# A change to a kernel

A Trainium2 kernel in raw Bass. Each change is traced through the code before it is run; then its result is given, and at the end why.

## The inputs

From the reference program:

~~~python
D_MODEL = 1024
BATCH = 1
SEQ = 512
DEPTH = 2
HEAD_DIM = 64
A_HEADS = 6
A_PATTERNS = ((128, 1), (512, 4), (2048, 16))
B_HEADS = 6
C_Q_HEADS = 6
C_KV_HEADS = 2
C_GROUP = C_Q_HEADS // C_KV_HEADS
C_WINDOW = 128
N_BRANCHES = 3
A_WIDTH = A_HEADS * HEAD_DIM
B_WIDTH = B_HEADS * HEAD_DIM
C_Q_WIDTH = C_Q_HEADS * HEAD_DIM
C_KV_WIDTH = C_KV_HEADS * HEAD_DIM
IN_SIZES = (A_WIDTH, A_WIDTH, A_WIDTH, B_WIDTH, B_WIDTH, B_WIDTH, B_HEADS,
            C_Q_WIDTH, C_KV_WIDTH, C_KV_WIDTH, N_BRANCHES * D_MODEL)
IN_COLS = sum(IN_SIZES)
BLOCK = 128
ROPE_THETA = 10000.0
RMS_EPS = 1e-6
NEG_INF = -1e30
PEER_HEADS = 8
PEER_DK = 256
PEER_DK_HALF = PEER_DK // 2
N_KEYS = 128
N_EXPERTS = N_KEYS * N_KEYS
PEER_TOPK = 16
PEER_CHUNK = 128
kernel_name = "hybrid_dilated_fox_swasink_peer"
_drawn_inputs = setup_inputs
def setup_inputs(seed: int = 0) -> dict:
    key = jax.random.key(seed)
    ks = jax.random.split(key, 18)
    f32 = jnp.float32
    def nrm(k, shape, scale):
        return jax.random.normal(k, shape, f32) * scale
    return {
        "x": nrm(ks[0], (BATCH, SEQ, D_MODEL), 1.0),
        "positions": jnp.broadcast_to(jnp.arange(SEQ, dtype=jnp.int32), (BATCH, SEQ)),
        "norm1_g": 1.0 + nrm(ks[1], (DEPTH, D_MODEL), 0.05),
        "w_in": nrm(ks[2], (DEPTH, D_MODEL, IN_COLS), D_MODEL ** -0.5),
        "b_forget": 2.0 + nrm(ks[3], (DEPTH, B_HEADS), 0.5),
        "sinks": nrm(ks[4], (DEPTH, C_Q_HEADS), 0.5),
        "b_gate": nrm(ks[5], (DEPTH, N_BRANCHES, D_MODEL), 0.1),
        "w_br_a": nrm(ks[6], (DEPTH, A_WIDTH, D_MODEL), A_WIDTH ** -0.5),
        "w_br_b": nrm(ks[7], (DEPTH, B_WIDTH, D_MODEL), B_WIDTH ** -0.5),
        "w_br_c": nrm(ks[8], (DEPTH, C_Q_WIDTH, D_MODEL), C_Q_WIDTH ** -0.5),
        "w_out": nrm(ks[9], (DEPTH, D_MODEL, D_MODEL), D_MODEL ** -0.5),
        "norm2_g": 1.0 + nrm(ks[10], (DEPTH, D_MODEL), 0.05),
        "peer_wq": nrm(ks[11], (DEPTH, D_MODEL, PEER_HEADS * PEER_DK), D_MODEL ** -0.5),
        "peer_k1": nrm(ks[12], (DEPTH, N_KEYS, PEER_DK_HALF), PEER_DK_HALF ** -0.5),
        "peer_k2": nrm(ks[13], (DEPTH, N_KEYS, PEER_DK_HALF), PEER_DK_HALF ** -0.5),
        "peer_u": nrm(ks[14], (DEPTH, N_EXPERTS, D_MODEL), D_MODEL ** -0.5),
        "peer_v": nrm(ks[15], (DEPTH, N_EXPERTS, D_MODEL), PEER_HEADS ** -0.5),
        "final_g": 1.0 + nrm(ks[16], (D_MODEL,), 0.05),
    }
def setup_inputs(seed=0):
    import zlib
    import numpy as np
    out = dict(_drawn_inputs(seed))
    spreads = {}
    factors = {'sinks': 5.131}
    for name, (base, spread) in spreads.items():
        noise = np.random.default_rng([zlib.crc32(name.encode()), seed]).standard_normal(out[name].shape)
        drawn = base * np.exp(spread * noise) if base else spread * noise
        out[name] = __import__('jax').numpy.asarray(drawn.astype(out[name].dtype))
    for name, factor in factors.items():
        out[name] = (out[name] * factor).astype(out[name].dtype)
    return out
~~~

## The kernel

This version passes the check below. Parts that the changes do not touch are left out, as marked.

~~~python
from contextlib import ExitStack
import numpy as np
import concourse.bass as bass
from concourse import mybir
ALU = mybir.AluOpType
ACT = mybir.ActivationFunctionType
F32 = mybir.dt.float32
F32R = mybir.dt.float32r
I32 = mybir.dt.int32
U32 = mybir.dt.uint32
AX = mybir.AxisListType
P = 128
T, D = 512, 1024
NT, NK = T // P, D // P
DH = 64
HEADS = 6
HP = HEADS // 2
TOPK = 16
PH = 8
# ... lines 20 to 22 left out
CW = 2048
KV_CHUNKS, KV_COLS = 2, 4 * DH
PROJ_CHUNKS, PROJ_COLS = 4, 226
# ... lines 26 to 28 left out
C_ATT, C_MRG, C_OUT, C_WQ, C_U, C_V = KV_CHUNKS + HP * PROJ_CHUNKS, NK * 3, 4, PH, 64, 64
P_MRG = C_ATT // 2
P_OUT = P_MRG + C_MRG // 2
P_WQ = P_OUT + C_OUT // 2
P_U = P_WQ + C_WQ // 2
P_V = P_U + C_U // 2
PAIRS = P_V + C_V // 2
# ... lines 36 to 41 left out
NG = NU // NT
LB = (4, 5, 2, 3)
LS = len(LB)
# ... lines 45 to 58 stand in the diff
PI_PARTS = (6.28125, 0.00193500518798828125, TWO_PI - 6.28125 - 0.00193500518798828125)
PI_BELOW = float(np.nextafter(np.float32(np.pi), np.float32(0)))
def wait_alone(eng, sem, value, passed):
    eng.wait_ge(sem, value)
    eng.sem_inc(passed, 1)
class Count:
    def __init__(self, sem):
        self.sem, self.n = sem, 0
    def __call__(self, ins):
        ins.then_inc(self.sem, 1)
        self.n += 1
        return self.n
class Chain:
    def __init__(self, eng, sem, before, per, passed=None):
        self.eng, self.sem, self.before, self.per, self.n = eng, sem, before, per, 0
        self.passed = passed
    def __call__(self, ins):
        self.n += 1
        ins.then_inc(self.sem, 1)
        if self.passed:
            wait_alone(self.eng, self.sem, self.before + self.n, self.passed)
        else:
            self.eng.wait_ge(self.sem, self.before + self.n)
    def end(self):
        assert self.n == self.per, (self.n, self.per)
def bc(ap, axis, n):
    ap = ap.unsqueeze(axis)
    shape = list(ap.shape)
    shape[axis] = n
    return ap.broadcast_to(shape)
def blocks(br, qi):
# ... lines 90 to 97 stand in the diff
        def sem(name):
            return ctx.enter_context(nc.semaphore(name))
        ps = [ctx.enter_context(nc.psum_tensor(f"bank{i}", [P, T], F32)) for i in range(8)]
        h = sb("h", [P, NT, D])
        xT_hi, xT_lo = sb("xT_hi", [P, NK, T], F32R), sb("xT_lo", [P, NK, T], F32R)
        raw = [sb(f"raw{s}", [P, CW]) for s in range(2)]
        hi = [sb(f"hi{s}", [P, CW], F32R) for s in range(2)]
        lo = [sb(f"lo{s}", [P, CW], F32R) for s in range(2)]
        ident, iota = sb("ident_sb", [P, P]), sb("iota_sb", [P, P])
# ... lines 107 to 137 left out
        acc, part = sb("acc", [P, T], to=merge), sb("part", [P, T], to=merge)
        xs = sb("xs", [P, NT, D], to=merge)
        merge.close()
        mixer.close()
# ... lines 142 to 160 stand in the diff
        far_of = far_of.rearrange("p (x n) -> p x n", x=4)
        idx_t = sb("idx_t", [P, NT, 2, P], to=find)
# ... lines 163 to 177 stand in the diff
        zeros_ready, rows_zeroed = sem("zeros_ready"), sem("rows_zeroed")
        h_done, square_link, rstd_link, xs_done, x_ps, x_hi, x_lo = (
            sem(n) for n in ("h_done", "square_link", "rstd_link", "xs_done", "x_ps", "x_hi", "x_lo"))
        kv_ev, kv_link, kv_copied = sem("kv_ev"), sem("kv_link"), sem("kv_copied")
        proj_ev, rope_link, heads_ps, heads_act, heads_dve = (
            sem(n) for n in ("proj_ev", "rope_link", "heads_ps", "heads_act", "heads_dve"))
        f_ps, f_x, f_act, f_link, cum_hi, cum_lo = (
            sem(n) for n in ("f_ps", "f_x", "f_act", "f_link", "cum_hi", "cum_lo"))
        s_ps, mx_link, lg_done, ex_done, den_link, pn_done, tr_done, pt_done, pv_done, o_hi, o_lo = (
            sem(n) for n in ("s_ps", "mx_link", "lg_done", "ex_done", "den_link", "pn_done", "tr_done",
                             "pt_done", "pv_done", "o_hi", "o_lo"))
        sig_done, gated, acc_link, mg_hi_done, mg_lo_done, out_ps, out_added = (
            sem(n) for n in ("sig_done", "gated", "acc_link", "mg_hi_done", "mg_lo_done", "out_ps", "out_added"))
# ... lines 191 to 199 stand in the diff
        prod_done, w_hi_done, w_done, y_ps = (
            sem(n) for n in ("prod_done", "w_hi_done", "w_done", "y_ps"))
        final_in, out_ready, stored = sem("final_in"), sem("out_ready"), sem("stored")
        CR = 2
# ... lines 204 to 210 left out
        @block.sync
        def _(sp):
            for dst, src in first_loads:
# ... lines 214 to 223 stand in the diff
                sp.wait_ge(out_ready, tt + 1)
                sp.dma_start(out[tt], xs[:, tt]).then_inc(stored, 16)
            sp.wait_ge(stored, 16 * NT)
        @block.gpsimd
        def _(pool):
# ... lines 229 to 237 stand in the diff
                for br in range(3):
                    link(pool.memset(qT[br][0][DH:P, :], 0.0))
                    link(pool.memset(qT[br][1][0:DH, :], 0.0))
                link(pool.memset(cum[:].bitcast(F32), 0.0))
                link.end()
                wait_alone(pool, kv_link, 6 * (l + 1), pool_passed)
                with pool.Fori(0, HP) as hp:
                    b = l * HP + hp
                    wait_alone(pool, o_lo, NG * b + 1, pool_passed)
                    for x, col in enumerate((0, V_COL[2])):
                        pool.tensor_copy(proj[:, :, col:col + P],
                                         kv[:].rearrange("p t m c d -> p t (m c d)")[:, :, bass.ds(hp * DH + 2 * x * P, P)]
                                         ).then_inc(kv_copied, 1)
# ... lines 251 to 304 stand in the diff
                act.wait_ge(raw_in[s], 16 * p + 16)
                act.wait_ge(w_used, 2 * p + s + 1)
                act.activation(hi[s][:], raw[s][:], ACT.Copy).then_inc(hi_done, 1)
            def ahead(p, s):
                split_hi(p + s, 1 - s)
            def tile(tt):
                return slice(tt * P, tt * P + P)
            act.sem_inc(q_ev, CR)
            act.sem_inc(sc_ev, CR)
# ... lines 314 to 320 stand in the diff
            act.activation(sin[:], sin[:], ACT.Sin)
            act.activation(cos[:], cos[:], ACT.Sin).then_inc(tables_ready, 1)
            def squares(q):
                act.activation(rms[:, 0:1], eps[:], ACT.Sqrt)
                link = Chain(act, square_link, 2 * NT * q, 2 * NT)
                for tt in range(NT):
                    act.wait_ge(h_done, NT * q + tt + 1)
                    link(act.activation(xs[:, tt], h[:, tt], ACT.Square, accum_out=ss[:, tt:tt + 1]))
                    link(act.activation(rms[:, tt:tt + 1], ss[:, tt:tt + 1], ACT.Sqrt, scale=1.0 / D, bias=eps[:, 0:1]))
                link.end()
            def x_split_hi(q):
# ... lines 332 to 338 stand in the diff
                x_split_hi(2 * l)
                act.wait_ge(consts_in, CONSTS)
                for s in range(KV_CHUNKS):
                    ahead(lp, s)
                act.wait_ge(w_used, 2 * lp + KV_CHUNKS + CR)
# ... lines 344 to 348 left out
                with act.Fori(0, HP) as hp:
# ... lines 350 to 375 left out
                    for u in range(NU + O_HI - NT + 1):
# ... lines 377 to 393 left out
                        if u >= O_HI and (u - O_HI) % NT == 0:
                            g = (u - O_HI) // NT
                            br, hh, _ = UNITS[4 * g]
                            rows = slice(hh * DH, hh * DH + DH)
# ... lines 398 to 416 left out
                def q_evac(n, s):
                    act.wait_ge(w_used, 2 * (lp + P_WQ) + n + 1 + CR)
                    act.wait_ge(sc_ps, l * PH + n + 1)
# ... lines 420 to 422 left out
                def s_evac(n, s):
                    act.wait_ge(sc_ps, l * PH + n + 1 + CR)
                    for half in range(2):
                        last = act.activation(scores[:, n, half], ps[4 + 2 * s + half][:].rearrange("p (a n) -> p a n", a=NT), ACT.Copy)
# ... lines 427 to 432 stand in the diff
                            split_hi(lp + P_WQ + j + 1, s)
                            q_evac(2 * j + s + 1, 1 - s)
                        s_evac(2 * j + s, s)
                with act.Fori(0, PH // 2 - 1) as j:
                    q_steps(j, False)
                q_steps(PH // 2 - 1, True)
                def gelu(j, s, which):
# ... lines 440 to 450 stand in the diff
                        act.wait_ge(shift_ready, l + 1)
                        act.activation(g_t[:], g_t[:], ACT.Exp).then_inc(exp_ready, 1)
                    gelu(st // 2, st % 2, 0)
# ... lines 454 to 482 stand in the diff
                    act.activation(w_hi[:, s], act_in[:, s], ACT.Copy).then_inc(w_hi_done, 1)
                with act.Fori(J_TAIL, C_U // 2) as j:
                    for s in range(2):
# ... lines 486 to 499 stand in the diff
        def _(dve):
            def split_lo(p, s):
                dve.wait_ge(hi_done, 2 * p + s + 1)
                dve.tensor_tensor(lo[s][:], raw[s][:], hi[s][:].bitcast(F32), ALU.subtract).then_inc(lo_done, 1)
            def ahead(p, s):
                split_lo(p + s, 1 - s)
            dve.sem_inc(lo_done, CR)
            dve.sem_inc(o_lo, 1)
            dve.sem_inc(gated, CR)
            dve.sem_inc(out_added, CR)
            dve.sem_inc(w_done, CR)
# ... lines 511 to 544 left out
            def o_split_lo(b, hp, g):
                br, hh, _ = UNITS[4 * g]
                rows = slice(hh * DH, hh * DH + DH)
# ... lines 548 to 552 left out
            found, looked = Count(topk_link), Count(look_link)
            for l in range(DEPTH):
                lp = l * PAIRS
# ... lines 556 to 643 left out
                with dve.Fori(0, NK // M_BLOCKS) as j:
                    for m in range(3 * M_BLOCKS):
# ... lines 646 to 649 left out
                        dst = acc if br == 0 else part
# ... lines 651 to 659 left out
                for n in range(C_OUT):
                    s = n % 2
                    ahead(lp + P_OUT + n // 2, s)
                    for tp in range(2):
                        dve.wait_ge(out_ps, 2 * (l * C_OUT + n) + tp + 1)
                        hv = h[:, 2 * tp:2 * tp + 2, n * 256:(n + 1) * 256]
                        last = dve.tensor_tensor(hv, hv, ps[4 + 2 * s + tp][:].rearrange("p (a c) -> p a c", a=2), ALU.add)
                        if n == C_OUT - 1:
                            last.then_inc(h_done, 2)
                    if n < C_OUT - 1:
                        last.then_inc(out_added, 1)
# ... lines 671 to 676 stand in the diff
                        at[r] = found(dve.max(v(r)[:, 0:8], src(r)))
                    for r in rows:
                        dve.wait_ge(topk_link, at[r])
# ... lines 680 to 682 left out
                    for r in rows:
                        dve.wait_ge(topk_link, at[r])
                        at[r] = found(dve.max(v(r)[:, 8:16], rest(r)))
                    for r in rows:
                        dve.wait_ge(topk_link, at[r])
# ... lines 688 to 720 left out
                def lookup(tt, half):
                    look = looks[:, half]
                    dve.wait_ge(look_link, looked.n)
                    if tt > 0:
                        dve.wait_ge(idx_done, 2 * (l * NT + tt) + half - 1)
                    looked(dve.tensor_tensor(look, bc(slot_of[:, half, tt * P:(tt + 1) * P], 2, TOPK),
                                             bc(iota[:, 0:TOPK], 1, P), ALU.is_equal))
                    dve.wait_ge(look_link, looked.n)
                    look4 = look.rearrange("p (h k) a -> p h k a", h=PH)
                    of_tile = top_i[:, tt, half].rearrange("p (h k) -> p h k", h=PH)
                    looked(dve.tensor_tensor(look4, look4, bc(of_tile, 2, TOPK), ALU.mult))
                    dve.wait_ge(look_link, looked.n)
                    dve.tensor_reduce(idx_t[:, tt, half], look, AX.X, ALU.add).then_inc(idx_done, 1)
# ... lines 734 to 739 stand in the diff
                        dve.wait_ge(look_link, looked.n)
# ... lines 741 to 790 stand in the diff
                dve.scalar_tensor_tensor(out=xs[:, tt], in0=h[:, tt], scalar=rstd[:, tt:tt + 1], in1=final_g,
                                         op0=ALU.mult, op1=ALU.mult).then_inc(out_ready, 1)
        @block.tensor
        def _(pe):
# ... lines 795 to 801 stand in the diff
                pe.wait_ge(lo_done, 2 * p + s + 1 + CR)
            def product(dst, a_, b_, first, last):
                pe.matmul(dst, a_[0], b_[0], start=first, stop=False)
                pe.matmul(dst, a_[0], b_[1], start=False, stop=False)
                return pe.matmul(dst, a_[1], b_[0], start=False, stop=last)
            def chunk(s, width, k):
                return [x[:, 0:k * width].rearrange("p (k c) -> p k c", k=k) for x in (hi[s], lo[s])]
            def at(pair, *ix):
                return [x[(slice(None), *ix)] for x in pair]
            xT = (xT_hi, xT_lo)
# ... lines 812 to 822 left out
            with pe.Fori(0, DEPTH) as l:
                lp = l * PAIRS
# ... lines 825 to 836 left out
                with pe.Fori(0, HP) as hp:
                    b = l * HP + hp
                    for c in range(PROJ_CHUNKS):
# ... lines 840 to 844 left out
                        for tt in range(NT):
                            dst = ps[4 + 2 * s + tt // 2][:, (tt % 2) * 256:(tt % 2) * 256 + PROJ_COLS]
# ... lines 847 to 864 left out
                    def logits(u):
# ... lines 866 to 868 left out
                        dst = ps[LB[u % LS]][:, 0:len(bl) * P]
# ... lines 870 to 927 left out
                for n in range(C_OUT):
# ... lines 929 to 932 left out
                    for tt in range(NT):
                        dst = ps[4 + 2 * s + tt // 2][:, (tt % 2) * 256:(tt % 2) * 256 + 256]
# ... lines 935 to 972 left out
                def experts(j, s, i, first=0, end=NK):
                    k = l * C_U + 2 * j + s
                    if first == 0:
                        if i == 0:
                            take(lp + P_U + j, s)
# ... lines 978 to 984 stand in the diff
                    for i in range(2):
                        experts(st // 2, st % 2, i)
                    tt = st - IDX_STEP
# ... lines 988 to 994 stand in the diff
                def gates_of(q, slot):
                    pe.wait_ge(oh_done, q + 1)
                    pe.wait_ge(g_ev, q + 1)
                    for r in range(G_TOK):
                        o = onehot[:, slot, r]
                        last = pe.matmul(ps[4 + slot][:, tile(r)], o[:, 1], o[:, 0], start=True, stop=True)
                    last.then_inc(g_ps, 1)
# ... lines 1002 to 1018 stand in the diff
                    for wp, vp in ((w_hi, 0), (w_hi, 1), (w_lo, 0)):
                        for nh in range(2):
                            last = pe.matmul(ps[2 * tt + nh][:], wp[:, s, i, tile(tt)], v[vp][:, 2 * i + nh],
                                             start=False, stop=False)
                    return last
                def v_steps(j, last_pair):
                    for s in range(2):
                        take(lp + P_V + j, s)
# ... lines 1027 to 1042 stand in the diff
                    last.then_inc(y_ps, 1)
def constants():
    t, s = np.arange(P)[:, None], np.arange(T)[None, :]
# ... lines 1046 to 1060 left out
def layout(x, positions, norm1_g, w_in, b_forget, sinks, b_gate, w_br_a, w_br_b, w_br_c, w_out, norm2_g,
           peer_wq, peer_k1, peer_k2, peer_u, peer_v, final_g):
    depth = w_in.shape[0]
    A = HEADS * DH
    at, n = {}, 0
    for name, size in (("qa", A), ("ka", A), ("va", A), ("qb", A), ("kb", A), ("vb", A), ("f", HEADS),
                       ("qc", A), ("kc", 2 * DH), ("vc", 2 * DH), ("gate", 3 * D)):
        at[name] = n
        n += size
    stream = np.zeros((depth * 2 * PAIRS, P, CW), np.float32)
    head = np.arange(DH)
    for l in range(depth):
# ... lines 1073 to 1078 left out
        for hp in range(HP):
            two = [2 * hp, 2 * hp + 1]
            cols = [at["f"] + np.array(two)]
# ... lines 1082 to 1084 left out
            cols = np.concatenate(cols)
            part = np.zeros((NK, P, PROJ_CHUNKS * PROJ_COLS), np.float32)
            part[:, :, :len(cols)] = w[:, :, cols]
            part = part.reshape(NK, P, PROJ_CHUNKS, PROJ_COLS).transpose(2, 1, 0, 3)
# ... lines 1089 to 1103 left out
    out = {
        "stream": stream,
        "x": x.reshape(NT, P, D).transpose(1, 0, 2),
# ... lines 1107 to 1112 stand in the diff
        "keysT": np.stack([peer_k1, peer_k2], axis=1).transpose(3, 0, 1, 2),
    }
    return {k: np.ascontiguousarray(v) for k, v in out.items()}
# ... lines 1116 to 1126 left out
~~~

## The check

Each version is built for the chip and then run in the instruction-level simulator with its race detector on. The run must end, and the outputs must be finite and agree with the reference within bounds. A version can fail by a data race, a semaphore race, a deadlock, NaN or inf, wrong values, a read of memory that it has not written, or a refusal by the build. The simulator fills memory that was never written with NaN and refuses most reads of bytes that still belong to an earlier tile.

## Change 1, to the kernel above

~~~diff
--- before.py
+++ after.py
@@ -45,14 +45,29 @@
 HB = (4, 5, 2, 3, 0, 1)
 NORM_AFTER, TURN_AFTER = 1, 2
 O_HI, O_LO = 8, 9
-FIND_STEPS = 14
-EXP_STEP, IDX_STEP = 7, 10
+FIND_STEPS = 12
+EXP_STEP, IDX_STEP = 7, 9
 NEAR, FAR = 4, 4
 CANDS = NEAR * TOPK + (TOPK - NEAR) * FAR
-G_STEPS, G_PER_STEP, G_TOK = 32, 4, 4
+NDT = NT - 1
+TD = NDT * P
+ROWED = NT - 1
+G_RING, G_PER_STEP, G_TOK = 4, 2, 4
+GROUPS = TD // G_TOK
+G_STEPS = GROUPS // G_PER_STEP
 J_G = FIND_STEPS // 2
 J_TAIL = J_G + G_STEPS // 2
-HALF = 64
+SLICE = 32
+SLICES = TD // SLICE
+SLICE_STEPS = SLICE // (G_TOK * G_PER_STEP)
+V_LOADS, I_PER_LOAD = 16, 8
+V_CHUNKS = C_V // V_LOADS
+NR = 8
+ROW_OPS = 2 * P
+U_ROWS_PER_STEP, V_ROWS_PER_PAIR = 2, 5
+U_ROW_OPS = U_ROWS_PER_STEP * (C_U - FIND_STEPS)
+FIRST_ROWS = 96
+FIRST_PAIR, REST_PAIR = 0, 7
 ZEROED = 7
 TWO_PI = 2 * np.pi
 ROUND = 1.5 * 2.0 ** 23
@@ -90,8 +105,8 @@
     return list(range(max(0, qi - 1) if br == 2 else 0, qi + 1))
 def build(nc, a, out):
     DEPTH = a["bgate"].shape[1]
-    act_d = nc.dram_tensor("act_d", (P, P, T), F32, kind="Internal").ap()
-    gate_d = nc.dram_tensor("gate_d", (T // HALF, P, P * HALF), F32, kind="Internal").ap()
+    act_d = nc.dram_tensor("act_d", (C_U, P, 2 * TD), F32, kind="Internal").ap()
+    gate_d = nc.dram_tensor("gate_d", (SLICES, P, P * SLICE), F32, kind="Internal").ap()
     with ExitStack() as ctx:
         def sb(name, shape, dt=F32, to=ctx):
             return to.enter_context(nc.sbuf_tensor(name, shape, dt))
@@ -142,19 +157,19 @@
         start = ExitStack()
         select_in = sb("select_in", [P, 2, P], to=start)
         start.close()
-        idx1T, idx2T = sb("idx1T", [P, T]), sb("idx2T", [P, T])
-        gT = sb("gT", [P, T])
-        onehot = sb("onehot", [P, G_PER_STEP, G_TOK, 2, P])
-        act_s = sb("act_s", [P, 2, 2, T])
+        idx1T, idx2T = sb("idx1T", [P, TD]), sb("idx2T", [P, TD])
+        gT = sb("gT", [P, TD])
+        act_s = sb("act_s", [P, 2, 2, TD])
+        x_row = sb("x_row", [P, D])
+        ids = sb("ids", [P, P], U32)
+        act_row, g_row, w_row = sb("act_row", [P, P]), sb("g_row", [P, P]), sb("w_row", [P, P])
         find = ExitStack()
-        scores = sb("scores", [P, PH, 2, NT, P], to=find)
         qhT = sb("qhT", [P, 2, 2, T], to=find)
         top_s, top_p = sb("top_s", [P, NT, P], to=find), sb("top_p", [P, NT, P], U32, find)
         top_i = sb("top_i", [P, NT, 2, P], U32, find)
         vals = sb("vals", [P, NT, 2, TOPK], to=find)
         left = sb("left", [P, NT, 2, P], to=find)
         cand, cand2 = sb("cand", [P, NT, CANDS], to=find), sb("cand2", [P, NT, CANDS], to=find)
-        looks = scores[:].rearrange("p h b t n -> p (h b t n)")[:, 0:2 * P * TOPK].rearrange("p (x s a) -> p x s a", x=2, a=TOPK)
         slot_of = left[:].rearrange("p t b n -> p (t b n)").bitcast(U32)
         slot_of = slot_of.rearrange("p (x n) -> p x n", x=2)
         far_of = qhT[:].rearrange("p s b t -> p (s b t)").bitcast(U32)
@@ -163,15 +178,20 @@
         g_t, g_sum = sb("g_t", [P, NT, P], to=find), sb("g_sum", [P, NT * PH], to=find)
         find.close()
         table = ExitStack()
-        gate_s = sb("gate_s", [P, 2, P, HALF], to=table)
+        gate_s = sb("gate_s", [P, 2, P, SLICE], to=table)
+        onehot = sb("onehot", [P, G_RING, G_TOK, 2, P], to=table)
+        rows = sb("rows", [P, NR, D], to=table)
+        scores = rows[:].rearrange("p r d -> p (r d)").rearrange("p (h b t n) -> p h b t n", h=PH, b=2, t=NT)
+        looks = rows[:, 0:NR // 2].rearrange("p r d -> p (r d)").rearrange("p (x s a) -> p x s a", x=2, a=TOPK)
         table.close()
         weigh = ExitStack()
-        act_in = sb("act_in", [P, 2, 2, T], to=weigh)
-        gate_in = sb("gate_in", [P, 2, T // HALF, 2, HALF], to=weigh)
-        w_hi, w_lo = sb("w_hi", [P, 2, 2, T], F32R, weigh), sb("w_lo", [P, 2, 2, T], F32R, weigh)
+        gate_in = sb("gate_in", [P, 2, SLICES, I_PER_LOAD, SLICE], to=weigh)
+        w_lo, w_hi = sb("w_lo", [P, 2, 2, TD], F32R, weigh), sb("w_hi", [P, 2, 2, TD], F32R, weigh)
+        act_in = sb("act_in", [P, 2, 2, TD], to=weigh)
         weigh.close()
         first_in, x_in, consts_in = sem("first_in"), sem("x_in"), sem("consts_in")
-        dve_passed, pool_passed = sem("dve_passed"), sem("pool_passed")
+        dve_passed, pool_passed, sp_passed, act_passed = (
+            sem(n) for n in ("dve_passed", "pool_passed", "sp_passed", "act_passed"))
         raw_in = [sem(f"raw_in{s}") for s in range(2)]
         hi_done, lo_done, w_used = sem("hi_done"), sem("lo_done"), sem("w_used")
         tables_link, tables_ready, angle_ready = sem("tables_link"), sem("tables_ready"), sem("angle_ready")
@@ -191,9 +211,12 @@
         q_ev, sc_ps, sc_ev = sem("q_ev"), sem("sc_ps"), sem("sc_ev")
         topk_link, look_link, shift_ready, exp_ready, idx_done, g_done, idx_ps, idx_ev = (
             sem(n) for n in ("topk_link", "look_link", "shift_ready", "exp_ready", "idx_done", "g_done", "idx_ps", "idx_ev"))
-        u0_ps, gelu0, gelu1, act_stored = sem("u0_ps"), sem("gelu0"), sem("gelu1"), sem("act_stored")
+        u0_ps, gelu0, gelu1 = sem("u0_ps"), sem("gelu0"), sem("gelu1")
+        norm_in, x_row_done, ids_done, row_done = (sem(n) for n in ("norm_in", "x_row_done", "ids_done", "row_done"))
+        row_gelu, row_weighed = sem("row_gelu"), sem("row_weighed")
+        rows_in = [sem(f"rows_in{r}") for r in range(NR)]
         act_out = [sem(f"act_out{s}") for s in range(2)]
-        oh_done, g_ps, g_ev, gate_free = sem("oh_done"), sem("g_ps"), sem("g_ev"), sem("gate_free")
+        oh_done, g_ps, g_ev = sem("oh_done"), sem("g_ps"), sem("g_ev")
         gate_out = [sem(f"gate_out{s}") for s in range(2)]
         gate_ld = [sem(f"gate_ld{s}") for s in range(2)]
         act_ld = [sem(f"act_ld{s}") for s in range(2)]
@@ -214,10 +237,49 @@
                 sp.dma_start(dst[:], src).then_inc(first_in, 16)
             for dst, src in x_loads:
                 sp.dma_start(dst[:], src).then_inc(x_in, 16)
-            with sp.Fori(0, DEPTH * PAIRS) as p:
+            def load_raw(p, s):
+                sp.wait_ge(lo_done, 2 * p + s + 1)
+                sp.dma_start(raw[s][:], a["stream"][2 * p + s]).then_inc(raw_in[s], 16)
+            for l in range(DEPTH):
+                lp, done = l * PAIRS, l * C_V
+                with sp.Fori(0, P_V) as j:
+                    for s in range(2):
+                        load_raw(lp + j, s)
+                def load_act(j, s):
+                    wait_alone(sp, act_out[s], 16 * (l * (C_U // 2) + j) + 16, sp_passed)
+                    sp.wait_ge(w_done, done + 2 * j + s + 1)
+                    sp.dma_start(act_in[:, s].rearrange("p i t -> p (i t)"), act_d[2 * j + s]).then_inc(act_ld[s], 16)
+                def load_gates(v, slot, first=False):
+                    cols = bass.ds(v * I_PER_LOAD * SLICE, I_PER_LOAD * SLICE)
+                    if not first:
+                        sp.wait_ge(prod_done, done + V_CHUNKS * v - V_CHUNKS)
+                    sp.dma_start(gate_in[:, slot].rearrange("p q i t -> p q (i t)"),
+                                 gate_d[:, :, cols].rearrange("q j f -> j q f")).then_inc(gate_ld[slot], 16)
+                def v_loads(v, slot, last=False):
+                    for c in range(V_CHUNKS):
+                        load_raw(lp + P_V + v * V_CHUNKS // 2 + c // 2, c % 2)
+                        load_act(v * V_CHUNKS // 2 + c // 2, c % 2)
+                        if c == 1 and not last:
+                            load_gates(v + 1, 1 - slot)
+                load_raw(lp + P_V, 0)
+                wait_alone(sp, g_ps, GROUPS * (l + 1) + G_RING, sp_passed)
+                load_act(0, 0)
+                load_raw(lp + P_V, 1)
+                load_act(0, 1)
                 for s in range(2):
-                    sp.wait_ge(lo_done, 2 * p + s + 1)
-                    sp.dma_start(raw[s][:], a["stream"][2 * p + s]).then_inc(raw_in[s], 16)
+                    wait_alone(sp, gate_out[s], 16 * (SLICES // 2) * (l + 1), sp_passed)
+                wait_alone(sp, g_ev, GROUPS * (l + 1) + G_RING, sp_passed)
+                for v in range(2):
+                    load_gates(v, v, first=True)
+                for c in range(2, V_CHUNKS):
+                    load_raw(lp + P_V + c // 2, c % 2)
+                    load_act(c // 2, c % 2)
+                v_loads(1, 1)
+                with sp.Fori(1, V_LOADS // 2 - 1) as v:
+                    v_loads(2 * v, 0)
+                    v_loads(2 * v + 1, 1)
+                v_loads(V_LOADS - 2, 0)
+                v_loads(V_LOADS - 1, 1, last=True)
             sp.wait_ge(lo_done, 2 * DEPTH * PAIRS + CR)
             sp.dma_start(final_g, a["final_g"]).then_inc(final_in, 16)
             for tt in range(NT):
@@ -229,9 +291,7 @@
             pool.memset(zero_r[:].bitcast(F32), 0.0).then_inc(zeros_ready, 1)
             for dst, src in loads:
                 pool.dma_start(dst[:], src).then_inc(consts_in, 16)
-            pool.sem_inc(act_stored, CR)
-            pool.sem_inc(gate_free, CR)
-            with pool.Fori(0, DEPTH) as l:
+            for l in range(DEPTH):
                 lp = l * PAIRS
                 wait_alone(pool, x_lo, NK * (2 * l) + NK, pool_passed)
                 link = Chain(pool, rows_zeroed, ZEROED * l, ZEROED, passed=pool_passed)
@@ -251,54 +311,21 @@
                 def split_lo(p, s):
                     pool.wait_ge(hi_done, 2 * p + s + 1)
                     pool.tensor_tensor(lo[s][:], raw[s][:], hi[s][:].bitcast(F32), ALU.subtract).then_inc(lo_done, 1)
-                def step(p, s, split=False):
-                    wait_alone(pool, gelu1, 2 * p[0] + s + 2, pool_passed)
-                    pool.dma_start(act_d[bass.ds(4 * p[1] + 2 * s, 2)].rearrange("i j t -> j i t"),
-                                   act_s[:, s]).then_inc(act_out[s], 16)
-                    if split:
-                        split_lo(lp + P_U + p[1] + 1, s)
-                    pool.wait_ge(act_out[s], 16 * p[0] + 16)
-                    pool.sem_inc(act_stored, 1)
+                wait_alone(pool, out_ps, 2 * l * C_OUT + 1, pool_passed)
+                pool.dma_start(x_row[:], a["norm_rows"][l]).then_inc(norm_in, 16)
                 wait_alone(pool, lo_done, 2 * (lp + P_WQ) + 1 + CR, pool_passed)
                 split_lo(lp + P_WQ, 1)
-                with pool.Fori(1, C_WQ // 2 + 1) as j:
+                with pool.Fori(1, C_WQ // 2 + J_G) as j:
                     for s in range(2):
                         split_lo(lp + P_WQ + j, s)
-                with pool.Fori(0, J_G - 1) as j:
-                    for s in range(2):
-                        step((l * (C_U // 2) + j, j), s, split=True)
-                for s in range(2):
-                    step((l * (C_U // 2) + J_G - 1, J_G - 1), s, split=s == 0)
-                def half_tiles(w, first):
-                    for sl in range(2):
-                        for st in range(4):
-                            j = w * 4 + sl * 2 + st // 2 + J_G
-                            step((l * (C_U // 2) + j, j), st % 2)
-                            if st == 1 and not (first and sl == 0):
-                                pool.wait_ge(gate_out[1 - sl], 16 * (l * 4 + w + sl))
-                                pool.sem_inc(gate_free, 1)
-                        wait_alone(pool, g_ev, (l * 8 + w * 2 + sl) * 16 + 16 + G_PER_STEP, pool_passed)
-                        pool.dma_start(gate_d[w * 2 + sl], gate_s[:, sl].rearrange("p i t -> p (i t)")).then_inc(gate_out[sl], 16)
-                half_tiles(0, True)
-                with pool.Fori(1, 4) as w:
-                    half_tiles(w, False)
-                def load_step(j, s):
-                    wait_alone(pool, w_done, 2 * (l * (C_V // 2) + j) + s + 1, pool_passed)
-                    pool.dma_start(act_in[:, s], act_d[bass.ds(4 * j + 2 * s, 2)].rearrange("i j t -> j i t")).then_inc(act_ld[s], 16)
-                    pool.dma_start(gate_in[:, s].rearrange("p h i t -> p h (i t)"),
-                                   gate_d[:, :, bass.ds((4 * j + 2 * s) * HALF, 2 * HALF)].rearrange("h j f -> j h f")).then_inc(gate_ld[s], 16)
-                with pool.Fori(J_TAIL, C_U // 2 - 1) as j:
-                    for s in range(2):
-                        step((l * (C_U // 2) + j, j), s)
-                pool.wait_ge(gate_out[1], 16 * (l * 4 + 4))
-                pool.sem_inc(gate_free, 1)
-                load_step(0, 0)
-                load_step(0, 1)
-                for s in range(2):
-                    step((l * (C_U // 2) + C_U // 2 - 1, C_U // 2 - 1), s)
-                with pool.Fori(1, C_V // 2) as j:
-                    for s in range(2):
-                        load_step(j, s)
+                split_lo(lp + P_U + J_G, 0)
+                wait_alone(pool, ids_done, l + 1, pool_passed)
+                for n in range(ROW_OPS):
+                    if n >= NR:
+                        wait_alone(pool, row_done, ROW_OPS * l + n - NR + 1, pool_passed)
+                    pool.indirect_dma_start(rows[:, n % NR], None, a["u_rows" if n < P else "v_rows"],
+                                            bass.IndirectOffsetOnAxis(ids[:, n % P:n % P + 1], 0)
+                                            ).then_inc(rows_in[n % NR], 16)
         @block.scalar
         def _(act):
             def split_hi(p, s):
@@ -314,7 +341,7 @@
             act.sem_inc(gelu0, 1)
             act.sem_inc(idx_ev, 1)
             act.sem_inc(gelu1, 1)
-            act.sem_inc(g_ev, G_PER_STEP)
+            act.sem_inc(g_ev, G_RING)
             act.wait_ge(first_in, 16 * len(first_loads))
             act.activation(select[:], select_in[:], ACT.Copy)
             act.wait_ge(angle_ready, 1)
@@ -332,7 +359,7 @@
                 for k in range(NK):
                     act.wait_ge(x_ps, NK * q + k + 1)
                     act.activation(xT_hi[:, k], ps[k][:], ACT.Copy, scale=norm_g[:, q, k:k + 1]).then_inc(x_hi, 1)
-            with act.Fori(0, DEPTH) as l:
+            for l in range(DEPTH):
                 lp = l * PAIRS
                 squares(2 * l)
                 split_hi(lp, 0)
@@ -427,6 +454,7 @@
                     last.then_inc(sc_ev, 1)
                 split_hi(lp + P_WQ, 1)
                 q_evac(0, 0)
+                wait_alone(act, x_row_done, l + 1, act_passed)
                 def q_steps(j, last_pair):
                     for s in range(2):
                         if not (last_pair and s == 1):
@@ -440,11 +468,16 @@
                     k = l * C_U + 2 * j + s
                     if which == 0:
                         act.wait_ge(u0_ps, k + 1)
-                        act.wait_ge(act_stored, k + 1)
-                        act.activation(act_s[:, s, 0], ps[0][:], ACT.Gelu).then_inc(gelu0, 1)
+                        if not (isinstance(j, int) and j == l == 0):
+                            act.wait_ge(act_out[s], 16 * (l * (C_U // 2) + j))
+                        act.activation(act_s[:, s, 0], ps[0][:, 0:TD], ACT.Gelu).then_inc(gelu0, 1)
                     else:
                         act.wait_ge(w_used, 2 * (lp + P_U + j) + s + 1 + CR)
-                        act.activation(act_s[:, s, 1], ps[1][:], ACT.Gelu).then_inc(gelu1, 1)
+                        act.activation(act_s[:, s, 1], ps[1][:, 0:TD], ACT.Gelu).then_inc(gelu1, 1)
+                def store_act(j, s):
+                    wait_alone(act, gelu0, l * C_U + 2 * j + s + 2, act_passed)
+                    act.wait_ge(gelu1, l * C_U + 2 * j + s + 2)
+                    act.dma_start(act_d[2 * j + s], act_s[:, s].rearrange("p i t -> p (i t)")).then_inc(act_out[s], 16)
                 for st in range(FIND_STEPS):
                     ahead(lp + P_U + st // 2, st % 2)
                     if st == EXP_STEP:
@@ -454,29 +487,34 @@
                     gelu(st // 2, st % 2, 1)
                     tt = st - IDX_STEP
                     if tt >= 0:
-                        act.wait_ge(idx_ps, l * NT + tt + 2)
+                        act.wait_ge(idx_ps, l * NDT + tt + 2)
                         act.activation(idx1T[:, tile(tt)], ps[2][:, 0:P], ACT.Copy)
                         act.activation(idx2T[:, tile(tt)], ps[2][:, P:2 * P], ACT.Copy)
                         act.activation(gT[:, tile(tt)], ps[2][:, 2 * P:3 * P], ACT.Copy).then_inc(idx_ev, 1)
+                    store_act(st // 2, st % 2)
                 def g_evac(w, sl, q):
-                    ht = l * 8 + w * 2 + sl
-                    act.wait_ge(g_ps, ht * 16 + q + 1 + G_PER_STEP)
-                    if q == 0:
-                        act.wait_ge(gate_free, ht + 1)
-                    src = ps[4 + q % G_PER_STEP][:].rearrange("p (t i) -> p i t", t=G_TOK)
-                    dst = gate_s[:, bass.ds(sl, 1), :, q * G_TOK:(q + 1) * G_TOK].rearrange("p o i t -> p (o i) t")
+                    n = l * GROUPS + (w * 2 + sl) * SLICE // G_TOK + q
+                    act.wait_ge(g_ps, n + 1 + G_RING)
+                    if q == 0 and not (isinstance(w, int) and w == l == 0):
+                        act.wait_ge(gate_out[sl], 16 * (l * SLICES // 2 + w))
+                    src = ps[4 + q % G_RING][:].rearrange("p (t i) -> p i t", t=G_TOK)
+                    dst = gate_s[:, sl, :, q * G_TOK:(q + 1) * G_TOK]
                     act.activation(dst, src, ACT.Copy).then_inc(g_ev, 1)
-                with act.Fori(0, 4) as w:
-                    with act.Fori(0, 2) as sl:
-                        for st in range(4):
-                            j, s = w * 4 + sl * 2 + st // 2 + J_G, st % 2
+                def g_slices(w):
+                    for sl in range(2):
+                        for st in range(SLICE_STEPS):
+                            j, s = J_G + (w * 2 + sl) * SLICE_STEPS // 2 + st // 2, st % 2
                             ahead(lp + P_U + j, s)
-                            g_evac(w, sl, 4 * st)
                             gelu(j, s, 0)
-                            g_evac(w, sl, 4 * st + 1)
-                            g_evac(w, sl, 4 * st + 2)
+                            g_evac(w, sl, 2 * st)
                             gelu(j, s, 1)
-                            g_evac(w, sl, 4 * st + 3)
+                            g_evac(w, sl, 2 * st + 1)
+                            store_act(j, s)
+                        act.wait_ge(g_ev, l * GROUPS + (w * 2 + sl + 1) * SLICE // G_TOK + G_RING)
+                        act.dma_start(gate_d[w * 2 + sl], gate_s[:, sl].rearrange("p i t -> p (i t)")).then_inc(gate_out[sl], 16)
+                g_slices(0)
+                with act.Fori(1, SLICES // 2) as w:
+                    g_slices(w)
                 def weights_hi(k, s):
                     act.wait_ge(prod_done, l * C_V + k + 1)
                     act.wait_ge(w_used, 2 * (lp + P_V) + k + 1)
@@ -486,14 +524,22 @@
                         ahead(lp + P_U + j, s)
                         gelu(j, s, 0)
                         gelu(j, s, 1)
+                        store_act(j, s)
                 weights_hi(0, 0)
-                def v_steps(j, last_pair):
+                def gelu_rows(first, end):
+                    act.wait_ge(row_done, ROW_OPS * l + end)
+                    act.activation(w_row[:, first:end], act_row[:, first:end], ACT.Gelu).then_inc(row_gelu, 1)
+                def v_steps(j, last_pair=False):
                     for s in range(2):
                         if not (last_pair and s == 1):
                             ahead(lp + P_V + j, s)
                             weights_hi(2 * j + s + 1, 1 - s)
-                with act.Fori(0, C_V // 2 - 1) as j:
-                    v_steps(j, False)
+                gelu_rows(0, FIRST_ROWS)
+                with act.Fori(0, REST_PAIR) as j:
+                    v_steps(j)
+                gelu_rows(FIRST_ROWS, P)
+                with act.Fori(REST_PAIR, C_V // 2 - 1) as j:
+                    v_steps(j)
                 v_steps(C_V // 2 - 1, True)
             squares(2 * DEPTH)
         @block.vector
@@ -671,6 +717,10 @@
                 dve.wait_ge(h_done, NT * (2 * l + 2))
                 dve.sem_inc(out_added, 1)
                 x_split_lo(2 * l + 1)
+                dve.wait_ge(norm_in, 16 * (l + 1))
+                dve.wait_ge(xs_done, NT * (2 * l + 2))
+                dve.tensor_tensor(x_row[:], x_row[:], xs[:, ROWED], ALU.mult).then_inc(x_row_done, 1)
+                dve.wait_ge(x_row_done, l + 1)
                 def top16(rows, src, v, i, rest):
                     at = {}
                     for r in rows:
@@ -734,6 +784,12 @@
                 for tt in range(NT):
                     lookup(tt, 0)
                     lookup(tt, 1)
+                    if tt == ROWED:
+                        dve.wait_ge(idx_done, 2 * NT * (l + 1))
+                        looked(dve.tensor_scalar(idx_t[:, tt, 0], idx_t[:, tt, 0], P * l, None, ALU.add))
+                        dve.wait_ge(look_link, looked.n)
+                        dve.scalar_tensor_tensor(out=ids[:], in0=idx_t[:, tt, 0], scalar=P, in1=idx_t[:, tt, 1],
+                                                 op0=ALU.mult, op1=ALU.add).then_inc(ids_done, 1)
                     if tt == 0:
                         dve.wait_ge(exp_ready, l + 1)
                         looked(dve.tensor_reduce(g_sum[:], g_, AX.X, ALU.add))
@@ -741,50 +797,71 @@
                         looked(dve.reciprocal(g_sum[:], g_sum[:]))
                         dve.wait_ge(look_link, looked.n)
                         dve.tensor_tensor(g_, g_, bc(g_sum[:], 2, TOPK), ALU.mult).then_inc(g_done, 1)
+                        dve.wait_ge(g_done, l + 1)
+                        dve.tensor_copy(g_row[:], g_t[:, ROWED])
+                def row_op(n):
+                    row, k = rows[:, n % NR], slice(n % P, n % P + 1)
+                    if n == 0:
+                        dve.wait_ge(idx_done, 2 * NT * (l + 1))
+                    dve.wait_ge(rows_in[n % NR], 16 * ((ROW_OPS * l + n) // NR + 1))
+                    if n < P:
+                        last = dve.tensor_tensor_reduce(row, row, x_row[:], 1.0, 0.0, ALU.mult, ALU.add, act_row[:, k])
+                    else:
+                        dve.wait_ge(row_done, ROW_OPS * l + n)
+                        last = dve.scalar_tensor_tensor(out=h[:, ROWED], in0=row, scalar=w_row[:, k], in1=h[:, ROWED],
+                                                        op0=ALU.mult, op1=ALU.add)
+                    last.then_inc(row_done, 1)
+                def weigh_rows(part, first, end):
+                    dve.wait_ge(row_gelu, 2 * l + part + 1)
+                    dve.tensor_tensor(w_row[:, first:end], w_row[:, first:end], g_row[:, first:end],
+                                      ALU.mult).then_inc(row_weighed, 1)
+                    dve.wait_ge(row_weighed, 2 * l + part + 1)
                 dve.wait_ge(lo_done, 2 * (lp + P_U + J_G) + 1 + CR)
-                wait_alone(dve, idx_ev, NT * (l + 1) + 1, dve_passed)
-                with dve.Fori(0, G_STEPS // 2) as it:
-                    for s in range(2):
-                        for b in range(G_PER_STEP):
-                            if b == 2:
-                                ahead(lp + P_U + J_G + it, s)
-                            q = it * 8 + s * 4 + b
-                            dve.wait_ge(g_ps, l * P + q + 1)
-                            for r in range(G_TOK):
-                                t = bass.ds(q * G_TOK + r, 1)
-                                o = onehot[:, b, r]
-                                dve.tensor_scalar(o[:, 0], iota[:], idx1T[:, t], gT[:, t], ALU.is_equal, ALU.mult)
-                                last = dve.tensor_scalar(o[:, 1], iota[:], idx2T[:, t], None, ALU.is_equal)
-                            last.then_inc(oh_done, 1)
-                with dve.Fori(J_TAIL, C_U // 2) as j:
-                    for s in range(2):
-                        ahead(lp + P_U + j, s)
-                def weigh_step(j, s):
-                    k = l * C_V + 2 * j + s
-                    dve.wait_ge(act_ld[s], 16 * (l * (C_V // 2) + j) + 16)
-                    dve.wait_ge(gate_ld[s], 16 * (l * (C_V // 2) + j) + 16)
-                    a_ = act_in[:, s].rearrange("p i (h t) -> p i h t", t=HALF)
-                    for i in range(2):
-                        last = dve.tensor_tensor(a_[:, i], a_[:, i], gate_in[:, s, :, i], ALU.mult)
-                    last.then_inc(prod_done, 1)
-                    dve.wait_ge(prod_done, k + 1)
+                wait_alone(dve, idx_ev, NDT * (l + 1) + 1, dve_passed)
+                for st in range(C_U - FIND_STEPS):
+                    p, s = lp + P_U + J_G + st // 2, st % 2
+                    for b in range(G_PER_STEP if st < G_STEPS else 0):
+                        q = st * G_PER_STEP + b
+                        dve.wait_ge(g_ps, l * GROUPS + q + 1)
+                        for r in range(G_TOK):
+                            t = slice(q * G_TOK + r, q * G_TOK + r + 1)
+                            o = onehot[:, q % G_RING, r]
+                            dve.tensor_scalar(o[:, 0], iota[:], idx1T[:, t], gT[:, t], ALU.is_equal, ALU.mult)
+                            last = dve.tensor_scalar(o[:, 1], iota[:], idx2T[:, t], None, ALU.is_equal)
+                        last.then_inc(oh_done, 1)
+                    ahead(p, s)
+                    for n in range(U_ROWS_PER_STEP):
+                        row_op(st * U_ROWS_PER_STEP + n)
+                def weigh_step(c):
+                    s, k, v = c % 2, l * C_V + c, l * V_LOADS + c // V_CHUNKS
+                    dve.wait_ge(act_ld[s], 16 * (k // 2 + 1))
+                    dve.wait_ge(gate_ld[v % 2], 16 * (v // 2 + 1))
+                    a_ = act_in[:, s].rearrange("p i (q t) -> p i q t", t=SLICE)
+                    i = 2 * (c % V_CHUNKS)
+                    g_in = gate_in[:, v % 2, :, i:i + 2].rearrange("p q i t -> p i q t")
+                    dve.tensor_tensor(a_, a_, g_in, ALU.mult).then_inc(prod_done, 1)
                     dve.wait_ge(w_hi_done, k + 1)
                     dve.tensor_tensor(w_lo[:, s], act_in[:, s], w_hi[:, s].bitcast(F32), ALU.subtract).then_inc(w_done, 1)
-                weigh_step(0, 0)
-                def v_steps(j, last_pair):
-                    for s in range(2):
-                        if not (last_pair and s == 1):
-                            ahead(lp + P_V + j, s)
-                            weigh_step(j + s, 1 - s)
-                with dve.Fori(0, C_V // 2 - 1) as j:
-                    v_steps(j, False)
-                v_steps(C_V // 2 - 1, True)
-                for tt in range(NT):
-                    dve.wait_ge(y_ps, NT * l + tt + 1)
+                weigh_step(0)
+                n = U_ROW_OPS
+                for c in range(C_V - 1):
+                    ahead(lp + P_V + c // 2, c % 2)
+                    weigh_step(c + 1)
+                    if c == 2 * FIRST_PAIR:
+                        weigh_rows(0, 0, FIRST_ROWS)
+                    if c == 2 * REST_PAIR:
+                        weigh_rows(1, FIRST_ROWS, P)
+                    while n < min(ROW_OPS, U_ROW_OPS + (c + 1) * V_ROWS_PER_PAIR // 2):
+                        row_op(n)
+                        n += 1
+                assert n == ROW_OPS
+                dve.wait_ge(row_done, ROW_OPS * (l + 1))
+                for tt in range(NDT):
+                    dve.wait_ge(y_ps, NDT * l + tt + 1)
                     for nh in range(2):
                         hv = h[:, tt, nh * T:(nh + 1) * T]
                         last = dve.tensor_tensor(hv, hv, ps[2 * tt + nh][:], ALU.add)
-                    last.then_inc(h_done, 1)
+                    last.then_inc(h_done, 2 if tt == NDT - 1 else 1)
             dve.wait_ge(final_in, 16)
             for tt in range(NT):
                 row_scale(2 * DEPTH, tt)
@@ -795,7 +872,7 @@
             pe.sem_inc(w_used, CR)
             pe.sem_inc(sc_ps, CR)
             pe.sem_inc(idx_ps, 1)
-            pe.sem_inc(g_ps, G_PER_STEP)
+            pe.sem_inc(g_ps, G_RING)
             pe.wait_ge(x_in, 16 * len(x_loads))
             pe.wait_ge(zeros_ready, 1)
             def take(p, s):
@@ -978,7 +1055,7 @@
                         pe.wait_ge((gelu0, gelu1)[i], k + 1)
                     w = chunk(s, P, 2 * NK)
                     for kk in range(first, end):
-                        last = product(ps[i][:], at(w, i * NK + kk), at(xT, kk), kk == 0, kk == NK - 1)
+                        last = product(ps[i][:, 0:TD], at(w, i * NK + kk), at(xT, kk, slice(0, TD)), kk == 0, kk == NK - 1)
                     if end == NK:
                         last.then_inc(w_used if i else u0_ps, 1)
                 for st in range(FIND_STEPS):
@@ -988,7 +1065,7 @@
                     if tt >= 0:
                         pe.wait_ge(idx_done, 2 * (l * NT + tt) + 2)
                         pe.wait_ge(g_done, l + 1)
-                        pe.wait_ge(idx_ev, l * NT + tt + 1)
+                        pe.wait_ge(idx_ev, l * NDT + tt + 1)
                         pe.transpose(ps[2][:, 0:P], idx_t[:, tt, 0], ident[:])
                         pe.transpose(ps[2][:, P:2 * P], idx_t[:, tt, 1], ident[:])
                         pe.transpose(ps[2][:, 2 * P:3 * P], g_t[:, tt], ident[:]).then_inc(idx_ps, 1)
@@ -1002,17 +1079,16 @@
                 with pe.Fori(0, G_STEPS // 2) as it:
                     for s in range(2):
                         for i in range(2):
-                            for n in range(2):
-                                experts(J_G + it, s, i, n * NK // 2, (n + 1) * NK // 2)
-                                gates_of(l * P + it * 8 + s * 4 + 2 * i + n, 2 * i + n)
+                            experts(J_G + it, s, i)
+                            gates_of(l * GROUPS + it * 4 + s * 2 + i, s * 2 + i)
                 with pe.Fori(J_TAIL, C_U // 2) as j:
                     for s in range(2):
                         for i in range(2):
                             experts(j, s, i)
                 pe.wait_ge(gelu0, C_U * (l + 1) + 1)
                 pe.wait_ge(gelu1, C_U * (l + 1) + 1)
-                pe.wait_ge(g_ev, P * (l + 1) + G_PER_STEP)
-                for bank in range(8):
+                pe.wait_ge(g_ev, GROUPS * (l + 1) + G_RING)
+                for bank in range(2 * NDT):
                     pe.matmul(ps[bank][:], zero_r[:, 0:P], zero_r[:], start=True, stop=False)
                 def weighted(s, i, tt):
                     v = chunk(s, T, 4)
@@ -1027,16 +1103,16 @@
                         pe.wait_ge(w_done, l * C_V + 2 * j + s + 1 + CR)
                         if not (last_pair and s == 1):
                             for i in range(2):
-                                for tt in range(NT):
+                                for tt in range(NDT):
                                     last = weighted(s, i, tt)
                             last.then_inc(w_used, 1)
                 with pe.Fori(0, C_V // 2 - 1) as j:
                     v_steps(j, False)
                 v_steps(C_V // 2 - 1, True)
-                for tt in range(NT):
+                for tt in range(NDT):
                     weighted(1, 0, tt)
                     last = weighted(1, 1, tt)
-                    if tt == NT - 1:
+                    if tt == NDT - 1:
                         last.then_inc(w_used, 1)
                     for nh in range(2):
                         last = pe.matmul(ps[2 * tt + nh][:], zero_r[:, 0:P], zero_r[:], start=False, stop=True)
@@ -1107,6 +1183,9 @@
         "pos": positions.reshape(NT, P).T,
         "norm_g": norms.transpose(2, 0, 1),
         "final_g": np.broadcast_to(final_g, (P, D)),
+        "norm_rows": np.broadcast_to(norm2_g[:, None], (depth, P, D)),
+        "u_rows": peer_u.reshape(-1, D),
+        "v_rows": peer_v.reshape(-1, D),
         "bgate": b_gate.reshape(depth, 3, NK, P).transpose(3, 0, 2, 1).reshape(P, depth, 3 * NK),
         "bforget": b_forget.reshape(depth * HP, 2).T,
         "sink": np.broadcast_to(sinks.reshape(-1), (P, depth * HEADS)),
~~~

### Trace

1. The hunks in order.
- Constants: `NDT=3`, `TD=384`, `ROWED=3`, `G_RING=4`, `G_PER_STEP=2`, `GROUPS=96`, `G_STEPS=48`, `J_G=6`, `J_TAIL=30`, `SLICES=12`, `SLICE_STEPS=4`, `V_CHUNKS=4`, `U_ROW_OPS=104`.
- DRAM: new shapes for `act_d` and `gate_d`.
- SBUF: `scores` and `looks` become views of `rows`. `onehot` moves to `table`, `weigh` is reordered, and `x_row`, `ids`, `act_row`, `g_row`, `w_row` are new.
- Semaphores: `act_stored` and `gate_free` go; `sp_passed`, `act_passed`, `norm_in`, `x_row_done`, `ids_done`, `row_done`, `row_gelu`, `row_weighed`, `rows_in` come.
- SP now loads activations and gates. Pool now issues 256 indirect gathers per layer. ACT now stores activations and gate slices.
- DVE treats token tile 3 by gathered rows. PE shrinks to three token tiles and six output banks.
- `layout` adds `norm_rows`, `u_rows`, `v_rows`.

2. SBUF overlays. `find` holds 8192 + 2048 + 2048 + 4096 + 512 + 4096 + 3584 + 4096 + 2048 + 128 = 30848 bytes. `gate_s` is 32768, `onehot` 16384, `rows` 32768. So `find` lies wholly under `gate_s`, and `scores` (32768 bytes, exactly `rows`) starts at 49152, clear of `find`. `looks` takes the first 16384 bytes of `rows`. In `weigh`, `gate_in` is 24576, then `w_lo`, `w_hi` and `act_in` at 6144 each, ending at 43008: under `gate_s` and `onehot`, never `rows`. The live gathers are safe. From `idx1T` on, this part goes from about 94 to 96.5 KiB. The full total cannot be formed, since the earlier allocations are left out.

3. Can `rows` be overwritten while `scores` or `looks` is live? Pool issues the first gather after `wait_alone(pool, ids_done, l + 1, ...)`. The `ids` instruction follows `dve.wait_ge(idx_done, 2 * NT * (l + 1))`, so the last reduce of `looks` is complete. In layer 1, `scores` is written after layer 0's `h_done`, which follows `dve.wait_ge(row_done, ROW_OPS * (l + 1))`. This closes.

4. Values of `ids`: tile 3's first index gains `128*l`, then `*128 + idx_t[...,1]` gives `16384*l + e`, at most 32767, exact in fp32 and in bounds for `peer_u.reshape(-1, D)`. The `look_link` wait separates the two operations. PE transposes only tiles 0 to 2, so the changed index does not reach it.

5. Gather ring. Gather n waits `row_done >= 256l+n-7`, so operation n-8 is done. DVE waits `rows_in[n % 8] >= 16*((256l+n)//8+1)`: n=0 gives 16, n=8 gives 32, n=255 gives 512. One transfer per slot semaphore is in flight, so the Trainium skill's warning in its DMA page about partial counts filling in for one another does not apply. The V operations accumulate into `h[:, 3]` after `row_done >= 256l+n`, which orders the read after write.

6. Row schedule. 52 U steps times 2 give 104 operations. At c=62 the bound is 104+157, clipped to 256, so the assertion holds. ACT's first gelu needs 96, already met. DVE's `weigh_rows(0)` at c=0 comes after `weigh_step(1)`, which ACT serves only after that gelu. The second gelu needs 128; DVE reaches 139 at c=13. Before blocking there, ACT has served chunks through 14, enough for DVE's `weigh_step(14)` at c=13. Chunk 15 and `weigh_rows(1)` are at c=14. The first use of column 96 is n=224, at c=48. No cycle. `g_row` has no semaphore, but later DVE instructions are incremented and waited on before its use, and the engine is strict FIFO.

7. Split duty. Pool splits (P_WQ,1), pairs P_WQ+1 through P_U+5, then (P_U+6,0). DVE waits `2*(lp+P_U+6)+1+CR`, exactly that count, and starts with (P_U+6,1). At st=51 it splits (P_V,0), and at c=62 (P_V+31,1). No gap or double count.

8. Gates. At group q DVE waits `g_ps >= 96l+q+1`; with the initial 4, group q-4 has been consumed. PE waits `oh_done` and `g_ev` at q+1, and its slot `s*2+i` equals q%4. ACT covers eight groups per slice over four steps, J running from 6 to 29, matching `J_TAIL`. The slice store waits `l*96+(2w+sl+1)*8+4`. Reuse waits `gate_out[sl] >= 16*(6l+w)`. These agree for w=0, 3 and 5. DVE's new `onehot` location is separate from `find`, and `gate_s` is first written after PE's gates, which follow `idx_ev`.

9. Activation stores. `store_act` waits `gelu0` and `gelu1` at k+2, counting the initial 1. The next `gelu(j, s, 0)` waits `act_out[s] >= 16*(32l+j)`, so one store per semaphore is in flight. SP waits the following multiple before reading `act_d[2*j+s]`.

10. SP at the V start. It loads (P_V,0), then blocks on `g_ps`; U steps need only earlier chunks, so this is no cycle. `act_in` then overwrites `onehot`, which PE has finished. `gate_in` waits both `gate_out` and `g_ev`. `w_lo` and `w_hi` are written only after `gate_ld`, hence after the `gate_s` stores. Gate load v waits `prod_done >= done+4(v-1)`, met when load v-2 is consumed. At c==1 of group v, `load_act` needs only chunk 4v-1, and `load_gates(v+1)` needs products through 4v-1, so both can proceed. Loads run 0, 1, 2..15 with the alternating slots used by `v % 2`.

11. Weights. Chunk c takes i=`2*(c%4)` out of eight, and both operands become [p,2,12,32]. Dropping the `prod_done` wait raises a question of a stale `act_in`; `dve.wait_ge(w_hi_done, k + 1)` closes it, since ACT waited for `prod_done` first. `w_lo` reuse is covered by the same increment, because ACT waits `w_used`.

12. PE banks 0 to 5 are cleared after `gelu0`, `gelu1` and all `g_ev`. Bank 2's index reads precede the gates. `h_done` rises by 1, 1, 2, four in all, the last after tile 3 is complete. `idx_ps` and `idx_ev` use `NDT` everywhere shown.

13. `x_row`. The norm row arrives after the first `out_ps`, and DVE waits `norm_in` and `xs_done` before multiplying. Its address reuses space of the closed mixer; whether an operand still read by the out matmuls lies there depends on lines left out. Likewise `q_evac(0, 0)` precedes ACT's `x_row_done` wait, and the offset of `xs` against `qhT` is not printed. The later `scores` writes are guarded by that wait. No fault is shown.

14. Build legality. The gather is on Pool, as the Trainium skill's DMA page requires for indirect transfers; the stores are on ACT. The signature of `tensor_tensor_reduce` and the `//` on loop registers are not documented by the Trainium skill, so both carry some risk without a finding. Numerically tile 3 is fp32 with `norm2_g`, gelu and gates in matching slot order.

15. No printed line yields a fault. The riskiest new access is the gather into `rows` over `scores` and `looks`, closed by the `idx_done` wait before `ids_done`. The remaining doubt is the early `x_row` write and the total space. The forecast is a pass.

Verdict before the run: it passes the check (chance of passing: 73 in 100).

### Result

The version passed the check. It also gave the right result on a Trainium2 chip.

## Why change 1 passed

A near version failed with a semaphore race:

~~~text
SemaphoreRace: DVE (I-10986) increments semaphore 117:h_done from 11 to 12 and is not ordered after Activation (I-5270)'s wait for it >= 9, which can be met by DVE (I-10979) (incremented it to 9) and also by this update: on hardware the wait may pass after either.
~~~

From that version to this one:

~~~diff
--- before.py
+++ after.py
@@ -862,6 +862,5 @@
                         hv = h[:, tt, nh * T:(nh + 1) * T]
                         last = dve.tensor_tensor(hv, hv, ps[2 * tt + nh][:], ALU.add)
-                    last.then_inc(h_done, 1)
-                dve.sem_inc(h_done, 1)
+                    last.then_inc(h_done, 2 if tt == NDT - 1 else 1)
             dve.wait_ge(final_in, 16)
             for tt in range(NT):
~~~

The handoff of `h` from one layer to the next was the easiest place to break. DVE adds PE's output to only `NDT` = 3 tiles, yet ACT's `squares` still waits `h_done >= NT * q + tt + 1`, so four counts per layer are needed. Tile 3 is finished earlier, under `dve.wait_ge(row_done, ROW_OPS * (l + 1))`. The line that keeps it right is `last.then_inc(h_done, 2 if tt == NDT - 1 else 1)`: 9, 10, then 12, each on a DVE add.

The near version gave 9, 10, 11 on the adds and the twelfth by a bare `dve.sem_inc(h_done, 1)`. The message names that update, 11 to 12 (I-10986), beside I-10979 (to 9) as one that may meet ACT's wait for >= 9 (I-5270). ACT could then square tile 0 before its add had finished.

The Trainium skill's PSUM page supplies the rule: a sequencer-only increment waits only for earlier instructions to be dispatched, while an increment on an engine instruction fires on its completion. The message applies it to this pair. A wrong value from that race on a chip was not run.

The trace in hindsight. The forecast was right. Step 12 came nearest the deciding place: it counted `h_done` as 1, 1, 2, four in all, and put the last after tile 3. It did not say that the extra count must ride on an add, or on a `sem_inc` ordered after the adds' increments, instead of a bare `sem_inc`, which is what the near version got wrong, so the main risk closed only by its count. Steps 3 to 11 close the ring, row, gate and weight risks. Step 13 left the `x_row` address and `xs` against `qhT` open on left-out lines, and step 14 left the `tensor_tensor_reduce` call and the loop-register `//` open. The pass and the correct chip result settle these for this build, along with the total space.

To carry over. When a change leaves fewer engine instructions to signal a semaphore whose waiters still expect the old count, check that the extra count is attached to the last producing instruction, or to a `sem_inc` that comes after a wait for the producers' increments or an explicit drain, and not to a bare `sem_inc` with neither.
